# A change to a kernel

A Trainium2 kernel in raw Bass. Each change is traced through the code before it is run; then its result is given, and at the end why.

## The inputs

From the reference program:

~~~python
D_MODEL = 1024
BATCH = 1
SEQ = 1024
DEPTH = 1
DEC_BATCH = 1
DEC_SEQ = 64
PAST_LEN = 512
CHUNK = 64
Q_BLOCK = 128
MLA_HEADS = 8
MLA_NOPE = 64
MLA_ROPE = 32
MLA_V = 64
MLA_Q_RANK = 384
MLA_KV_RANK = 256
RET_HEADS = 4
RET_DK = 64
RET_DV = 64
SB_HEADS = 4
SB_DK = 64
SB_DV = 64
MIX_WIDTH = MLA_HEADS * MLA_V + RET_HEADS * RET_DV + SB_HEADS * SB_DV
IN_WIDTHS = (MLA_Q_RANK, MLA_KV_RANK, MLA_ROPE,
             RET_HEADS * RET_DK, RET_HEADS * RET_DK, RET_HEADS * RET_DV, RET_HEADS * RET_DV,
             SB_HEADS * SB_DK, SB_HEADS * SB_DK, SB_HEADS * SB_DV)
IN_COLS = sum(IN_WIDTHS)
D_FF = 2816
CONV_W = 3
ROPE_BASE = 10000.0
EPS = 1e-6
kernel_name = "hybrid_streaming_encoder_step"
~~~

The reference program's inputs, by name, type and shape:

~~~text
x_prompt: float32 [1, 1024, 1024]
x_sample: float32 [1, 64, 1024]
c_prompt: float32 [1, 1024]
c_sample: float32 [1, 1024]
cache_mla_latent: float32 [1, 1, 512, 256]
cache_mla_krope: float32 [1, 1, 512, 32]
cache_sb_k: float32 [1, 1, 512, 4, 64]
cache_sb_v: float32 [1, 1, 512, 4, 64]
state_ret: float32 [1, 1, 4, 64, 64]
state_ffn_conv: float32 [1, 1, 2, 2816]
w_in: float32 [1, 1024, 2464]
g_q_norm: float32 [1, 384]
w_uq: float32 [1, 384, 768]
g_kv_norm: float32 [1, 256]
w_ukv: float32 [1, 256, 1024]
g_ret_norm: float32 [1, 256]
w_o: float32 [1, 1024, 1024]
w_up: float32 [1, 1024, 5632]
conv_w: float32 [1, 3, 2816]
conv_b: float32 [1, 2816]
w_down: float32 [1, 2816, 1024]
g_norm1: float32 [1, 1024]
g_norm2: float32 [1, 1024]
w_ada: float32 [1, 1024, 6144]
b_ada: float32 [1, 6144]
g_final: float32 [1024]
~~~

## The kernel

This version passes the check below. Parts that the changes do not touch are left out, as marked.

~~~python
from contextlib import ExitStack
import numpy as np
import concourse.bass as bass
from concourse import mybir
F32 = mybir.dt.float32
F32R = mybir.dt.float32r
ALU = mybir.AluOpType
ACT = mybir.ActivationFunctionType
AX = mybir.AxisListType.X
P = 128
D = 1024
KT = D // P
LP, LS = 1024, 64
T = LP + LS
PAST = 512
NTILE = 9
ROWS = [P] * 8 + [LS]
CHUNKS = [(0, 364), (364, 726), (726, 1088)]
# ... lines 19 to 23 left out
IN_COLS = 2464
ZG = 308
NZG = IN_COLS // ZG
# ... lines 27 to 29 left out
EPS = 1e-6
NEG = -1e30
# ... lines 32 to 42 stand in the diff
    return [(a, b, 0)] if b <= LP else [(a, LP, 0), (LP, b, 1)]
def chunk_of(t, runs=CHUNKS):
    end = min(P * (t + 1), T)
    return next(c for c, (a, b) in enumerate(runs) if end <= b)
# ... lines 47 to 94 left out
VEC_A = [("b_ada", 48, 0), ("g_norm1", 8, 48), ("g_norm2", 8, 56), ("c_prompt", 8, 64), ("c_sample", 8, 72),
         ("g_q_norm", 3, 80)]
N_A = 83
VEC_B = [("conv_w", 66, 0), ("conv_b", 22, 66)]
N_B = 88
N_C = 44
# ... lines 101 to 103 left out
UNITS = [(n, kind, h) for n in range(NTILE) for kind, h in KINDS]
FF_SPARE = KT * T - (4 * T + 2 * (T + 4) + T + 2 + 2 * CW + 8 + 4 * NF + 9)
# ... lines 106 to 111 stand in the diff
    return (q % KT, q // KT) if isinstance(f, int) and f == NF - 1 else divmod(q, 3)
PROJ_DONE = [PROJ.index((KT - 1, c)) + 1 for c in range(3)]
def rows_of(n):
    return ROWS[SEQ[n]]
# ... lines 116 to 122 left out
    return sum(size for _, size, _ in key_blocks(n))
# ... lines 124 to 129 left out
        for kind in "MS":
# ... lines 131 to 149 left out
def read_a(m, s):
    return len(READ_A) * m + sum(x < s for x in READ_A)
def read_d(m, s):
    return len(READ_D) * m + sum(x < s for x in READ_D)
def build(nc, I, O, stop_after=None):
# ... lines 155 to 161 stand in the diff
            return ctx.enter_context(nc.semaphore(name))
        def sbuf(scope):
            return lambda name, shape, dt=F32: scope.enter_context(nc.sbuf_tensor(name, [P, *shape], dt))
        keep = sbuf(ctx)
        psum = ctx.enter_context(nc.psum_tensor("psum", [P, 8, 512], F32))
        bank = [psum[:, i, :] for i in range(8)]
        ident = keep("ident_sb", [P])
        ones = keep("ones", [P])
        vec_a = keep("vec_a", [N_A])
        vec_b = keep("vec_b", [N_B])
        vec_c = keep("vec_c", [N_C])
# ... lines 173 to 179 stand in the diff
        rb = s1("rb", [T])
        sq_hn = s1("sq_hn", [5 * CW])
        sums_x = s1("sums_x", [NTILE])
        rstd_x = s1("rstd_x", [NTILE])
        first_scope = ExitStack()
        ada_first = sbuf(first_scope)("ada_first", [ADA_A, 4, 2, AG])
        first_scope.close()
        h_hi = s1("h_hi", [KT, T], F32R)
        h_lo = s1("h_lo", [KT, T], F32R)
# ... lines 189 to 199 stand in the diff
        x_in = sbuf(x_scope)("x_in", [NTILE, D])
        x_scope.close()
        w_hi = s1("w_hi", [2, KT, ZG], F32R)
        w_lo = s1("w_lo", [2, KT, ZG], F32R)
# ... lines 204 to 233 left out
        sums = s3("sums", [2])
# ... lines 235 to 298 left out
        s_const = sem("vectors_loaded")
        s_x = [sem(f"x_loaded_{i}") for i in range(NTILE)]
        s_set = sem("memsets_done")
        s_xt = sem("x_transposed")
        s_xeD = sem("xT_first_half_written")
        s_xeA = sem("xT_second_half_written")
        s_vt = sem("vectors_transposed")
# ... lines 306 to 322 stand in the diff
        s_dg = sem("diagonals_written")
        s_sq = sem("squares_written")
        s_ms = sem("squares_summed")
        s_ln = sem("log_written")
        s_rb = sem("rstd_written")
        s_hn = sem("normed_written")
        s_hhi = sem("h_hi_written")
        s_h = sem("h_lo_written")
        s_raw = [sem(f"w_raw_loaded_{i}") for i in range(2)]
# ... lines 332 to 337 stand in the diff
        s_tab = sem("mixer_constants_loaded")
        s_cau = sem("causal_mask_loaded")
# ... lines 340 to 413 left out
        class Chain:
            def __init__(self, eng, s):
                self.eng, self.s, self.n = eng, s, 0
            def link(self, ins):
                self.n += 1
                ins.then_inc(self.s, 1)
                self.eng.wait_ge(self.s, self.n)
        w_in_v = I["w_in"].rearrange("(k p) n -> p k n", p=P)
        w_ada_v = I["w_ada"].rearrange("(k p) n -> p k n", p=P)
        n_const = len(VEC_A) + len(VEC_B) + 1
# ... lines 424 to 427 left out
        def _(sp):
            sp.dma_start(ident[:], I["ident"]).then_inc(s_id, 16)
            for t in range(4):
                sp.dma_start(x_in[:ROWS[t], t, :], x_rows(t)).then_inc(s_x[t], 16)
            for i, vecs in enumerate((VEC_A, VEC_B, [("state_ffn_conv", 44, 0)])):
                for name, rows, at in vecs:
                    sp.dma_start(vec_in[at:at + rows, i, :], I[name]).then_inc(s_const, 16)
            for t in range(4, NTILE):
                sp.dma_start(x_in[:ROWS[t], t, :], x_rows(t)).then_inc(s_x[t], 16)
            def load_first(g):
# ... lines 438 to 449 stand in the diff
            for g in range(ADA_A - 1):
                load_first(g)
# ... lines 452 to 469 stand in the diff
                                ("k_decay", k_decay)):
# ... lines 471 to 473 left out
                elif len(flat.shape) == 4:
                    flat = flat.rearrange("p a b c -> p (a b c)")
                sp.dma_start(flat, I[name]).then_inc(s_tab, 16)
            sp.dma_start(g_kv[:], I["g_kv_norm"].broadcast_to([P, KVR])).then_inc(s_tab, 16)
            sp.dma_start(g_ret[:], I["g_ret_norm"].broadcast_to([P, 256])).then_inc(s_tab, 16)
# ... lines 479 to 483 left out
                        .then_inc(s_tab, 16)
# ... lines 485 to 494 stand in the diff
                r, t = rows_of(m), SEQ[m]
# ... lines 496 to 513 left out
            for name, at in (("sb_k", O_SK), ("sb_v", O_SV)):
                for who, lo, hi in (("p", 0, LP), ("s", LP, T)):
                    sp.dma_start(O[f"{who}_{name}"].rearrange("a b t h d -> (a b t) (h d)"),
                                 z_dram[lo:hi, at:at + 256]).then_inc(s_out, 16)
# ... lines 518 to 585 left out
            with sp.Fori(0, NF // 2 - 1) as i:
                for half in range(2):
                    at = 10 + 6 * i + 3 * half
# ... lines 589 to 596 left out
            sp.dma_start(g_fin, I["g_final"].broadcast_to([P, D])).then_inc(s_gf, 16)
            def store_final(t):
                sp.wait_ge(s_fy, t + 1)
                dst = O["y_prompt"][0, P * t:P * t + P, :] if t < 8 else O["y_sample"][0]
                sp.dma_start(dst, y_out[:ROWS[t], t % FIN_SLOTS, :]).then_inc(s_yst[t % FIN_SLOTS], 16)
# ... lines 602 to 609 left out
            for i in range(FIN_SLOTS):
# ... lines 611 to 623 stand in the diff
                d = 2 * half
                def tab(a, n):
                    return table[:r, a:a + n].unsqueeze(1).broadcast_to([r, heads, n])
# ... lines 627 to 632 left out
            def front(m, s):
                r, slot = rows_of(m), m % 2
                if s == 0:
# ... lines 636 to 645 left out
                    pool.tensor_tensor(kd[:r], rqk[:r, 4:8, :],
                                       k_decay[:r, int(m == 0), :].unsqueeze(2).broadcast_to([r, H_RET, DH]),
                                       ALU.mult).then_inc(s_rot, 1)
                if s == 1:
# ... lines 650 to 653 left out
                    pool.tensor_scalar(eg[:r], eg[:r], 1.0, None, ALU.add).then_inc(s_g1, 1)
                    ch.link(pool.tensor_tensor(gate[:r], x, g_ret[:r], ALU.mult))
                if s == 2:
                    pool.wait_ge(s_g2, m + 1)
                    pool.tensor_tensor(gate[:r], gate[:r], eg[:r], ALU.mult).then_inc(s_gate, 1)
# ... lines 659 to 671 left out
        def _(act):
            act.preload_act_table_set("natural_log_exp_and_others")
            def copy_x(t):
                act.wait_ge(s_xt, 2 * t + 2)
# ... lines 676 to 707 stand in the diff
                    act.wait_ge(s_ms, NTILE + j - 1)
                act.activation(norm_bufs[1]["sq"][:, j % 2, :b - a], res[:, k, a:b], ACT.Square).then_inc(s_sq, 1)
            def rstd(c):
                a, b = CHUNKS[c]
# ... lines 712 to 715 left out
                act.activation(out, out, ACT.Exp, scale=-0.5).then_inc(s_rb, 1)
            def h_high(n, c):
                for k in range(KT):
                    j = NH[n] + 8 * c + k
                    act.wait_ge(s_hn, j + 1)
                    base = NORM_RUNS[n][c][0]
                    for a, b, which in split_run(*NORM_RUNS[n][c]):
                        last = act.activation(norm_bufs[n]["hi"][:, k, a:b],
                                              norm_bufs[n]["hn"][:, (8 * c + k) % 3, a - base:b - base],
                                              ACT.Identity, bias=mod[:, 24 * n + k, which:which + 1])
                    last.then_inc(s_hhi, 1)
            def split_w_in(g, slot):
                for half in range(2):
                    act.wait_ge(s_raw[half], 16 * (g + 1))
                    act.activation(w_hi[:, slot, 4 * half:4 * half + 4], w_raw[:, half], ACT.Copy)\
                        .then_inc(s_whi, 1)
            def copy_rstd(c):
                at, n = 3 * P * c, sum(ROWS[3 * c:3 * c + 3])
                act.wait_ge(s_ms, 3 * c + 3)
                act.activation(rb[:, at:at + n], bank[6][:, 0:n], ACT.Copy).then_inc(s_rb, 1)
# ... lines 736 to 751 left out
            x_chunk(0)
# ... lines 753 to 803 stand in the diff
            act.activation(kT[64:96, :, 512:1024], bank[4][0:32, :].unsqueeze(1).broadcast_to([32, H_MLA, 512]),
                           ACT.Copy).then_inc(s_cA, 1)
            def cache_copy(s):
                if s < 4:
                    act.wait_ge(s_cT, 4 + s)
                    act.activation(kT[0:64, 2 * s, 512:1024], bank[s][0:64, :], ACT.Copy).then_inc(s_cA, 1)
                elif s == 4:
                    act.wait_ge(s_cT, 8)
                    act.activation(v_mla[:, 4:6, :], psum[:, 4:6, :], ACT.Copy).then_inc(s_cA, 1)
# ... lines 813 to 862 left out
            def softmax_exp(i):
# ... lines 864 to 866 left out
                if j >= 3:
                    before = max(x for x in range(i) if UNITS[x][1] == "M" and count_units("M", x) == j - 3)
                    nb = len(key_blocks(UNITS[before][0]))
                    act.wait_ge(s_tr, PIECE_NO["M", before, (nb + 3) // 4 - 1] + 1)
# ... lines 871 to 874 left out
            def stick_log(i):
# ... lines 876 to 879 left out
                if j >= 2:
                    before = [x for x in range(i) if UNITS[x][1] == "S"][-2]
                    nb = len(key_blocks(UNITS[before][0]))
                    act.wait_ge(s_tr, PIECE_NO["S", before, (nb + 3) // 4 - 1] + 1)
# ... lines 884 to 891 left out
            def copy_piece(x):
                kind, i, j = x
# ... lines 894 to 896 left out
                if kind == "X":
# ... lines 898 to 901 left out
                    act.activation(out, src[:, :, :r], ACT.Copy).then_inc(s_pt, 1)
# ... lines 903 to 915 left out
            def split_hi(n3, raw, slot, first=False):
                act.wait_ge(s_wl[raw], 16 * n3 + 16)
                if not first:
# ... lines 919 to 925 left out
                    else:
                        act.wait_ge(s_up, 6 * (n3 - 4) + 3 * raw)
                act.activation(wt_hi[:, slot], wt_raw[:, raw], ACT.Copy).then_inc(s_wh, 1)
# ... lines 929 to 946 left out
            for c, (lo, hi) in enumerate(CHUNKS):
                for k in (0, 4):
                    act.activation(a_hi[:, k:k + 4, lo:hi], mix_raw[:, k:k + 4, lo:hi], ACT.Copy).then_inc(s_mhi, 1)
# ... lines 950 to 966 left out
            act.wait_ge(s_h, NH[1] + 24)
            def copy_a(f, slot, first=False):
                for c in range(3):
                    act.wait_ge(s_up, 2 * c + 1 if isinstance(f, int) and f == 0 else 6 * f + c + 1)
# ... lines 971 to 973 left out
                    for a, b, which in segments(c):
                        at = a + 2 + 2 * which
# ... lines 976 to 988 left out
            def u_high(f, slot, c, first=False):
# ... lines 990 to 993 left out
                act.activation(u_hi[:, slot, a:b], u_val[:, c % 2, :b - a], ACT.Copy).then_inc(s_uh, 1)
# ... lines 995 to 1025 left out
        @block.vector
        def _(dve):
# ... lines 1028 to 1041 stand in the diff
                                bank[2 * (t % 2)][:, :].rearrange("p (k n) -> p k n", k=4)[:, :, :ROWS[t]])\
                    .then_inc(s_xeD, 1)
            def diagonals(c):
                dve.wait_ge(s_id, 16)
                dve.wait_ge(s_rs1, c + 1)
                for t in range(3 * c, 3 * c + 3):
# ... lines 1048 to 1059 stand in the diff
                                  w_hi[:, slot, 4 * half:4 * half + 4].bitcast(F32), ALU.subtract)\
                    .then_inc(s_wlo, 1)
            for t in range(3):
                copy_x(t)
            dve.wait_ge(s_vt, 3)
            dve.tensor_copy(vec_a[:], bank[7][:, 0:N_A]).then_inc(s_vec, 1)
            dve.tensor_copy(vec_b[:], bank[7][:, 128:128 + N_B]).then_inc(s_vec, 1)
            dve.tensor_copy(vec_c[:], bank[7][:, 256:256 + N_C]).then_inc(s_vec, 1)
            dve.wait_ge(s_silu, 1)
            dve.tensor_scalar(silu_e[:], silu_e[:], 1.0, None, ALU.add).then_inc(s_silu, 1)
            dve.wait_ge(s_silu, 2)
            dve.reciprocal(silu_e[:], silu_e[:]).then_inc(s_silu, 1)
# ... lines 1072 to 1095 stand in the diff
                                         op0=ALU.add, op1=ALU.mult).then_inc(s_scale, 1)
            def normed(n, c, k):
# ... lines 1098 to 1104 stand in the diff
                for a, b, which in split_run(*NORM_RUNS[n][c]):
                    last = dve.scalar_tensor_tensor(out=bufs["hn"][:, (8 * c + k) % 3, a - base:b - base],
                                                    in0=bufs["x"][:, k, a:b], scalar=scale_n[:, n, k, which:which + 1],
                                                    in1=bufs["rb"][:, a:b], op0=ALU.mult, op1=ALU.mult)
                last.then_inc(s_hn, 1)
            def h_low(n, c, k):
# ... lines 1111 to 1120 left out
                last.then_inc(s_h, 1)
            def norm(n, chunks):
                order = [(c, k) for c in chunks for k in range(KT)]
                for i, (c, k) in enumerate(order):
                    normed(n, c, k)
# ... lines 1126 to 1162 stand in the diff
            dve.memset(state[:], 0.0).then_inc(s_init, 1)
            dve.memset(zero[:], 0.0).then_inc(s_init, 1)
            dve.wait_ge(s_cT, 3)
            dve.memset(rqT[:], 0.0).then_inc(s_init, 1)
            dve.wait_ge(s_tab, 16 * N_TAB)
            dve.wait_ge(s_cau, 16)
# ... lines 1169 to 1175 stand in the diff
            def cache_copy(s):
                if s < 4:
                    dve.wait_ge(s_cT, 4 + s)
                    dve.tensor_copy(kT[0:64, 2 * s + 1, 512:1024], bank[s][64:128, :]).then_inc(s_cD, 1)
                elif s == 5:
                    dve.wait_ge(s_cT, 9)
                    dve.tensor_copy(v_mla[:, 6:8, :], psum[:, 0:2, :]).then_inc(s_cD, 1)
            def front(m, s):
# ... lines 1184 to 1187 left out
                if s == 0:
# ... lines 1189 to 1193 left out
                    dve.scalar_tensor_tensor(out=lat[:r], in0=x[:, O_KV:O_KV + KVR], scalar=rs[:r, 1:2],
                                             in1=g_kv[:r], op0=ALU.mult, op1=ALU.mult).then_inc(s_lat, 1)
# ... lines 1196 to 1240 left out
                if s == 11:
                    dve.wait_ge(s_fD, read_d(m + 1, 0))
                    ch.link(dve.tensor_tensor(oc2[:r], oc[:r], oc[:r], ALU.mult))
                    dve.tensor_reduce(stat[:r, 1, :], oc2[:r], AX, ALU.add).then_inc(s_var, 1)
            def retention_out(m):
# ... lines 1246 to 1250 left out
                dve.tensor_tensor(mixtok[:r, m % 2, 512:768], oc[:r].rearrange("p h d -> p (h d)"), gate[:r],
                                  ALU.mult).then_inc(s_ret, 1)
# ... lines 1253 to 1282 left out
            def head_output(i):
                n, kind, h = UNITS[i]
# ... lines 1285 to 1349 left out
            def taps(f, slot):
                dve.wait_ge(s_cv, f + 1)
                dve.scalar_tensor_tensor(out=conv[:], in0=a_ext[:, slot, 1:T + 3], scalar=f_vec[:, slot, 1:2],
                                         in1=conv[:], op0=ALU.mult, op1=ALU.add).then_inc(s_c1, 1)
# ... lines 1354 to 1358 left out
                dve.scalar_tensor_tensor(out=conv[:], in0=a_ext[:, slot, 0:T + 2], scalar=f_vec[:, slot, 0:1],
                                         in1=conv[:], op0=ALU.mult, op1=ALU.add).then_inc(s_cs, 1)
            def gate_u(f, slot, c):
                dve.wait_ge(s_up, 2 * c + 2 if isinstance(f, int) and f == 0 else 6 * f + 4 + c)
# ... lines 1363 to 1372 left out
            def u_low(f, slot, c):
                a, b = CHUNKS[c]
                dve.wait_ge(s_uh, 3 * f + c + 1)
                dve.tensor_tensor(u_lo[:, slot, a:b], u_val[:, c % 2, :b - a], u_hi[:, slot, a:b].bitcast(F32),
                                  ALU.subtract).then_inc(s_ul, 1)
# ... lines 1378 to 1414 left out
            def final(t):
# ... lines 1416 to 1421 left out
                dve.scalar_tensor_tensor(out=y_out[:r, i], in0=psum[:r, 2 * i:2 * i + 2, :]
                                         .rearrange("p a b -> p (a b)"), scalar=fin[:r, i, 2:3], in1=g_fin[:r],
                                         op0=ALU.mult, op1=ALU.mult).then_inc(s_fy, 1)
# ... lines 1425 to 1427 left out
            dve.tensor_copy(conv_rows[0:88, :], bank[7][0:88, 0:P]).then_inc(s_cvc, 1)
            for t in range(NTILE):
# ... lines 1430 to 1443 stand in the diff
                    pe.wait_ge(s_xeD, t - 1)
                    pe.wait_ge(s_xeA, t - 1)
                for j in range(2):
                    for k in range(4):
                        last = pe.transpose(bank[2 * (t % 2) + j][:, P * k:P * k + ROWS[t]],
                                            x_in[:ROWS[t], t, P * (4 * j + k):P * (4 * j + k) + P],
                                            ident[:ROWS[t], :ROWS[t]])
                    last.then_inc(s_xt, 1)
            def spread_rstd(c):
                if c == 0:
                    pe.wait_ge(s_set, 3)
                else:
                    pe.wait_ge(s_rb, c)
                for t in range(3 * c, 3 * c + 3):
                    pe.wait_ge(s_dg, t + 1)
# ... lines 1459 to 1514 stand in the diff
            last.then_inc(s_cT, 1)
            for j in range(4):
                for k in range(2):
                    last = pe.transpose(bank[2 + k][:, P * j:P * j + P], c_sk[:, j, P * k:P * k + P], ident[:])
# ... lines 1519 to 1530 left out
            def cache_step(s):
                if s < 4:
# ... lines 1533 to 1536 left out
                        pe.wait_ge(s_cD, 1)
# ... lines 1538 to 1543 stand in the diff
                        at = 2 * (s - 4) + j
                        last = values(bank[4 + j if s == 4 else j], c_latT[:, :, P * at:P * at + P], P)
                    last.then_inc(s_cT, 1)
            def front(m, s):
                r, slot, b7 = rows_of(m), m % 2, bank[7]
# ... lines 1549 to 1557 stand in the diff
                    pe.wait_ge(s_zi[slot], 48 * (m // 2 + 1))
                    for j, at in enumerate((O_SQ, O_SQ + P, O_SK, O_SK + P)):
                        last = turn(j, x[:, at:at + P], P)
                elif s == 1:
# ... lines 1562 to 1607 left out
            def scores(i):
                n, kind, h = UNITS[i]
                r, slot, w = rows_of(n), n % 2, n_keys(n)
                first = key_blocks(n)[0][0]
# ... lines 1612 to 1630 left out
            def transposes(x):
                kind, i, j = x
# ... lines 1633 to 1644 left out
                else:
                    n = UNITS[i][0]
                    r, u = rows_of(n), count_units(kind, i)
                    pe.wait_ge(s_p if kind == "M" else s_w, u + 1)
                    src = prob[:r, u % 3, :] if kind == "M" else esb[:r, u % 2, :]
                    first = key_blocks(n)[0][0]
# ... lines 1651 to 1654 left out
            def weigh(i):
                n, kind, h = UNITS[i]
# ... lines 1657 to 1772 left out
def make(nc, outs):
    I = {n: nc.dram_tensor(f"in_{n}", s, F32, kind="ExternalInput").ap() for n, s in {**INS, **TABLES}.items()}
# ... lines 1775 to 1785 left out
~~~

## The check

Each version is built for the chip and then run in the instruction-level simulator with its race detector on. The run must end, and the outputs must be finite and agree with the reference within bounds. A version can fail by a data race, a semaphore race, a deadlock, NaN or inf, wrong values, a read of memory that it has not written, or a refusal by the build. The simulator fills memory that was never written with NaN and refuses most reads of bytes that still belong to an earlier tile.

## Change 1, to the kernel above

~~~diff
--- before.py
+++ after.py
@@ -32,11 +32,15 @@
 RAW_SLOTS, WT_SLOTS = 3, 6
 N_TAB = 11
 AG = 512
-NORM_RUNS = ([(0, 128), (128, 364), (364, 726), (726, 1088)], CHUNKS)
-NH = (0, KT * 4)
+NORM_RUNS = ([(0, 128), (128, 384), (384, 640), (640, 896), (896, 1088)], CHUNKS)
+NH = (0, KT * 5)
+X_RUNS = [(0, 384), (384, 768), (768, 1088)]
 ADA_A, ADA_G = 4, 12
 MLA_SCALE = float(QD) ** -0.5
 SB_SCALE = float(DH) ** -0.5
+def ada_pieces(g, t):
+    at = (-1, 1, 3, 5, 7)[:ADA_AT.get(g, 0)]
+    return [sum(ADA_AT.get(x, 0) for x in range(g)) + at.index(t)] if t in at else []
 def segments(c):
     return split_run(*CHUNKS[c])
 def split_run(a, b):
@@ -106,6 +110,8 @@
 T_LAG = {"M": 2, "S": 5}
 EARLY_SPLIT = 103
 MIX_STEP = 17
+ADA_AT = {1: 5, 2: 5, 3: 5, 4: 5, 5: 4, 6: 4, 7: 4}
+ADA_SUMS = {(2, 1): 0, (3, 1): 1, (4, 1): 2, (5, 1): 3, (5, 3): 4, (6, 1): 5, (7, 1): 6, (7, 8): 7}
 PROJ = [(d, c) for d in range(KT - 2) for c in range(3)] + [(d, c) for c in range(3) for d in (KT - 2, KT - 1)]
 FIN_SLOTS = 3
 def down_order(f, q):
@@ -155,7 +161,6 @@
     ctx = ExitStack()
     z_dram = nc.dram_tensor("z_scratch", (T, IN_COLS), F32, kind="Internal").ap()
     xT_dram = nc.dram_tensor("xT_scratch", (P, KT, T), F32, kind="Internal").ap()
-    mod_dram = nc.dram_tensor("mod_scratch", (4, AG * (ADA_G - ADA_A)), F32, kind="Internal").ap()
     mixT_dram = nc.dram_tensor("mixT_scratch", (P, KT, T), F32, kind="Internal").ap()
     with ctx:
         def sem(name):
@@ -173,7 +178,6 @@
         mod = keep("mod", [48, 2])
         scale_n = keep("scale_n", [2, KT, 2])
         eps = keep("eps", [1])
-        mod_rows = keep("mod_rows", [P])
         early = ExitStack()
         s1 = sbuf(early)
         xT = s1("xT", [KT, T])
@@ -189,11 +193,8 @@
         vec_in = s1("vec_in", [3, P])
         silu_c = s1("silu_c", [2, KT])
         silu_e = s1("silu_e", [2, KT])
-        c_parts = s1("c_parts", [KT, 4], F32R)
         ada_raw = s1("ada_raw", [4, 2, AG])
-        ada_hi = s1("ada_hi", [4, AG], F32R)
-        ada_lo = s1("ada_lo", [4, AG], F32R)
-        ada_row = s1("ada_row", [2, AG])
+        ada_acc = s1("ada_acc", [2, 2, AG])
         z_out = s1("z_out", [3, ZG])
         w_raw = s1("w_raw", [2, 4, ZG])
         x_scope = ExitStack()
@@ -306,17 +307,11 @@
         s_vec = sem("vectors_written")
         s_silu = sem("silu_steps")
         s_siluv = sem("silu_ready")
-        s_chi = sem("silu_high_written")
-        s_cpl = sem("silu_low_written")
         s_first = [sem(f"first_ada_loaded_{i}") for i in range(4 * ADA_A)]
         s_ada = [sem(f"ada_loaded_{i}") for i in range(4)]
-        s_ahi = sem("ada_hi_written")
-        s_alo = sem("ada_lo_written")
-        s_adamm = sem("ada_rows_multiplied")
-        s_row = sem("ada_row_copied")
-        s_rowst = sem("ada_row_stored")
-        s_modl = sem("mod_rows_loaded")
-        s_modt = sem("mod_rows_transposed")
+        s_fada = sem("first_ada_multiplied")
+        s_acc = sem("ada_products_summed")
+        s_asum = sem("ada_sums_multiplied")
         s_mod = sem("mod_written")
         s_scale = sem("norm_scales_written")
         s_rs1 = sem("x_rstd_ready")
@@ -332,6 +327,7 @@
         s_whi = sem("w_hi_written")
         s_wlo = sem("w_lo_written")
         s_z = sem("z_multiplied")
+        s_zc0 = sem("first_z_group_copied")
         s_zc = sem("z_copied")
         s_zst = [sem(f"z_stored_{i}") for i in range(3)]
         s_xst = sem("xT_stored")
@@ -438,12 +434,11 @@
                 for q in range(4):
                     sp.dma_start(ada_first[:, g, q], w_ada_v[:, 2 * q:2 * q + 2, AG * g:AG * g + AG])\
                         .then_inc(s_first[4 * g + q], 16)
-            def load_ada(g):
-                for q in range(4):
-                    if not (isinstance(g, int) and g == ADA_A):
-                        sp.wait_ge(s_alo, 8 * g + 2 * q - 6)
-                    sp.dma_start(ada_raw[:, q], w_ada_v[:, 2 * q:2 * q + 2, bass.ds(g * AG, AG)])\
-                        .then_inc(s_ada[q], 16)
+            def load_ada(p):
+                if p >= 4:
+                    sp.wait_ge(s_acc, 4 * (p - 3))
+                g, q = ADA_A + p // 4, p % 4
+                sp.dma_start(ada_raw[:, q], w_ada_v[:, 2 * q:2 * q + 2, AG * g:AG * g + AG]).then_inc(s_ada[q], 16)
             def load_w_in(g, half):
                 sp.dma_start(w_raw[:, half], w_in_v[:, 4 * half:4 * half + 4, bass.ds(g * ZG, ZG)])\
                     .then_inc(s_raw[half], 16)
@@ -452,18 +447,22 @@
             load_w_in(0, 0)
             load_w_in(0, 1)
             load_first(ADA_A - 1)
-            load_ada(ADA_A)
+            for half in range(2):
+                sp.wait_ge(s_wlo, half + 1)
+                load_w_in(1, half)
+            for p in range(4):
+                load_ada(p)
             sp.wait_ge(s_xeD, NTILE)
             sp.wait_ge(s_xeA, NTILE)
-            def group_loads(g):
-                for half in range(2):
-                    sp.wait_ge(s_wlo, 2 * g + half + 1)
-                    load_w_in(g + 1, half)
-                load_ada(g + 1 + ADA_A)
-            group_loads(0)
             sp.dma_start(xT_dram, xT[:]).then_inc(s_xst, 16)
-            with sp.Fori(1, NZG - 1) as g:
-                group_loads(g)
+            for g in range(NZG):
+                for t in range(-1, NTILE):
+                    for p in ada_pieces(g, t):
+                        if p + 4 < 4 * (ADA_G - ADA_A):
+                            load_ada(p + 4)
+                    if t in (2, 4) and g + 2 < NZG:
+                        sp.wait_ge(s_wlo, 2 * (g + 1) + t // 2)
+                        load_w_in(g + 2, t // 2 - 1)
             sp.wait_ge(s_xst, 16)
             sp.wait_ge(s_h, NH[1])
             for name, tile_ in (("decayT", decayT), ("q_decayT", q_decayT), ("state_decay", state_decay),
@@ -485,10 +484,8 @@
             sp.dma_start(c_lat[:], I["cache_mla_latent"].rearrange("(j p) c -> p j c", p=P)).then_inc(s_cache, 16)
             sp.dma_start(c_sk[:], I["cache_sb_k"].rearrange("(j p) c -> p j c", p=P)).then_inc(s_cache, 16)
             sp.dma_start(c_kr[:], I["cache_mla_krope"].rearrange("(j p) c -> p j c", p=P)).then_inc(s_cache, 16)
-            sp.wait_ge(s_rowst, 16 * (ADA_G - ADA_A))
-            sp.dma_start(mod_rows[:], mod_dram.rearrange("r (j p) -> (r j) p", p=P)).then_inc(s_modl, 16)
             sp.wait_ge(s_z, 9 * NZG)
-            sp.wait_ge(s_adamm, 8 * ADA_G)
+            sp.wait_ge(s_asum, ADA_G - ADA_A)
             for i in range(3):
                 sp.wait_ge(s_zst[i], 16 * 3 * NZG)
             def load_z(m):
@@ -611,13 +608,14 @@
                 sp.wait_ge(s_yst[i], 16 * len(range(i, NTILE, FIN_SLOTS)))
         @block.gpsimd
         def _(pool):
-            def store_z(g):
+            def store_z(g, copied, before):
                 for t in range(NTILE):
-                    pool.wait_ge(s_zc, 9 * g + t + 1)
+                    pool.wait_ge(copied, 9 * g + (t + 1 - 9 * before))
                     pool.dma_start(z_dram[P * t:P * t + ROWS[t], bass.ds(g * ZG, ZG)],
                                    z_out[:ROWS[t], t % 3, :]).then_inc(s_zst[t % 3], 16)
-            with pool.Fori(0, NZG) as g:
-                store_z(g)
+            store_z(0, s_zc0, 0)
+            with pool.Fori(1, NZG) as g:
+                store_z(g, s_zc, 1)
             ch = Chain(pool, s_chP)
             pool.wait_ge(s_tab, 16 * N_TAB)
             def rope(x, heads, half, table, out, r):
@@ -676,32 +674,6 @@
                 act.activation(xT[:, 4:8, P * t:P * t + ROWS[t]],
                                bank[2 * (t % 2) + 1][:, :].rearrange("p (k n) -> p k n", k=4)[:, :, :ROWS[t]],
                                ACT.Copy).then_inc(s_xeA, 1)
-            def ada_high(g, q):
-                early_g = isinstance(g, int) and g < ADA_A
-                if early_g:
-                    act.wait_ge(s_first[4 * g + q], 16)
-                else:
-                    act.wait_ge(s_ada[q], 16 * (g - ADA_A) + 16)
-                raw = ada_first[:, g, q] if early_g else ada_raw[:, q]
-                for k in (2 * q, 2 * q + 1):
-                    if not (isinstance(g, int) and g == 0 and k < 4):
-                        act.wait_ge(s_adamm, 8 * g + k - 3)
-                    act.activation(ada_hi[:, k % 4], raw[:, k % 2], ACT.Copy).then_inc(s_ahi, 1)
-            def copy_row(g, slot):
-                act.wait_ge(s_adamm, 8 * g + 8)
-                act.activation(ada_row[0:4, slot], bank[5][0:4, :], ACT.Copy).then_inc(s_row, 1)
-            def copy_row_a(g):
-                if g >= 2:
-                    act.wait_ge(s_modt, g - 1)
-                copy_row(g, g % 2)
-            def store_row(i, slot):
-                if isinstance(i, int) and i == 0:
-                    act.wait_ge(s_modt, ADA_A)
-                else:
-                    act.wait_ge(s_rowst, 16 * i)
-                copy_row(i + ADA_A, slot)
-                act.wait_ge(s_row, i + ADA_A + 1)
-                act.dma_start(mod_dram[:, bass.ds(i * AG, AG)], ada_row[0:4, slot]).then_inc(s_rowst, 16)
             def square(c, k, j):
                 a, b = CHUNKS[c]
                 if j >= 2:
@@ -753,51 +725,36 @@
             act.wait_ge(s_vec, 1)
             act.activation(silu_e[:], vec_a[:, 64:80].rearrange("p (c k) -> p c k", c=2), ACT.Exp, scale=-1.0)\
                 .then_inc(s_silu, 1)
-            act.wait_ge(s_siluv, 1)
-            act.activation(c_parts[:, :, 0:2], silu_c[:].rearrange("p c k -> p k c"), ACT.Copy).then_inc(s_chi, 1)
             x_chunk(1)
-            ada_high(0, 0)
-            ada_high(0, 1)
             x_chunk(2)
-            ada_high(0, 2)
-            ada_high(0, 3)
             copy_rstd(2)
-            for g in range(1, ADA_A):
-                ada_high(g, 0)
-                ada_high(g, 1)
-                copy_row_a(g - 1)
-                if g == ADA_A - 1:
-                    act.wait_ge(s_xt, 2 * NTILE)
-                    split_w_in(0, 0)
-                ada_high(g, 2)
-                ada_high(g, 3)
-            copy_row_a(ADA_A - 1)
-            for c in range(len(NORM_RUNS[0])):
-                h_high(0, c)
-                if c == 0:
-                    ada_high(ADA_A, 0)
-                    ada_high(ADA_A, 1)
-            def group(g, slot, first=False, last=False):
-                if not first:
-                    store_row(g - 1, 1 - slot)
-                    act.wait_ge(s_z, 9 * g)
-                    ada_high(g + ADA_A, 0)
-                if not last:
-                    split_w_in(g + 1, 1 - slot)
-                for q in range(2 if first else 1, 4):
-                    ada_high(g + ADA_A, q)
-            group(0, 0, first=True)
-            group(1, 1)
-            with act.Fori(1, 3) as i:
-                for s in range(2):
-                    group(2 * i + s, s)
-            group(NZG - 2, 0)
-            group(NZG - 1, 1, last=True)
-            store_row(NZG - 1, 1)
+            act.wait_ge(s_xt, 2 * NTILE)
+            split_w_in(0, 0)
+            def copy_z(t):
+                act.wait_ge(s_z, t + 1)
+                if t >= 3:
+                    act.wait_ge(s_zst[t % 3], 16 * (t // 3))
+                act.activation(z_out[:ROWS[t], t % 3, :], bank[t % 3][:ROWS[t], 0:ZG], ACT.Copy).then_inc(s_zc0, 1)
+            h_high(0, 0)
+            h_high(0, 1)
+            copy_z(0)
+            h_high(0, 2)
+            copy_z(1)
+            copy_z(2)
+            h_high(0, 3)
+            copy_z(3)
+            copy_z(4)
+            h_high(0, 4)
+            split_w_in(1, 1)
+            for t in range(5, NTILE):
+                copy_z(t)
+            for g in range(1, NZG - 1):
+                act.wait_ge(s_z, 9 * g)
+                split_w_in(g + 1, (g + 1) % 2)
             ch = Chain(act, s_chA)
             for i in range(3):
                 act.wait_ge(s_zst[i], 16 * 3 * NZG)
-            act.wait_ge(s_rowst, 16 * (ADA_G - ADA_A))
+            act.wait_ge(s_asum, ADA_G - ADA_A)
             act.wait_ge(s_cT, 1)
             act.activation(c_latT, psum[:, 0:2, :], ACT.Copy).then_inc(s_cA, 1)
             act.wait_ge(s_cT, 3)
@@ -1028,14 +985,11 @@
             dve.memset(ones[:], 1.0).then_inc(s_set, 1)
             dve.memset(eps[:], EPS).then_inc(s_set, 1)
             dve.memset(sums_x[:], 1.0).then_inc(s_set, 1)
-            def write_mod(n, parts, at, count):
-                out = mod[:, at:at + count, :]
-                dve.wait_ge(s_modt, ADA_A + n)
-                dve.tensor_tensor(out, parts[:, 0], vec_a[:, at:at + count].unsqueeze(2).broadcast_to([P, count, 2]),
-                                  ALU.add).then_inc(s_mod, 1)
-                dve.wait_ge(s_mod, 2 * n + 1)
-                dve.tensor_tensor(out, parts[:, 1], out, ALU.add).then_inc(s_mod, 1)
-                dve.wait_ge(s_mod, 2 * n + 2)
+            def write_mod(n, sums, at, count):
+                dve.tensor_tensor(mod[:, at:at + count, :], sums,
+                                  vec_a[:, at:at + count].unsqueeze(2).broadcast_to([P, count, 2]), ALU.add)\
+                    .then_inc(s_mod, 1)
+                dve.wait_ge(s_mod, n + 1)
             def copy_x(t):
                 dve.wait_ge(s_xt, 2 * t + 1)
                 dve.tensor_copy(xT[:, 0:4, P * t:P * t + ROWS[t]],
@@ -1048,12 +1002,21 @@
                     if c:
                         dve.wait_ge(s_ms, t - 2)
                     dve.tensor_scalar(diag[:, t % 3], ident[:], rstd_x[:, t:t + 1], None, ALU.mult).then_inc(s_dg, 1)
-            def ada_low(g, q):
-                raw = ada_first[:, g, q] if isinstance(g, int) and g < ADA_A else ada_raw[:, q]
+            def ada_sum(p):
+                g, q = divmod(p, 4)
+                dve.wait_ge(s_ada[q], 16 * (g + 1))
+                if q == 0 and g >= 2:
+                    dve.wait_ge(s_asum, g - 1)
                 for k in (2 * q, 2 * q + 1):
-                    dve.wait_ge(s_ahi, 8 * g + k + 1)
-                    dve.tensor_tensor(ada_lo[:, k % 4], raw[:, k % 2], ada_hi[:, k % 4].bitcast(F32),
-                                      ALU.subtract).then_inc(s_alo, 1)
+                    for c in range(2):
+                        total, w = ada_acc[:, g % 2, c], ada_raw[:, q, k % 2]
+                        if k == 0:
+                            ins = dve.tensor_scalar(total, w, silu_c[:, c, k:k + 1], None, ALU.mult)
+                        else:
+                            dve.wait_ge(s_acc, 16 * g + 2 * (k - 1) + c + 1)
+                            ins = dve.scalar_tensor_tensor(out=total, in0=w, scalar=silu_c[:, c, k:k + 1], in1=total,
+                                                           op0=ALU.mult, op1=ALU.add)
+                        ins.then_inc(s_acc, 1)
             def split_w_in(g, slot, half):
                 dve.wait_ge(s_whi, 2 * g + half + 1)
                 dve.tensor_tensor(w_lo[:, slot, 4 * half:4 * half + 4], w_raw[:, half],
@@ -1072,24 +1035,15 @@
             dve.wait_ge(s_silu, 3)
             dve.tensor_tensor(silu_c[:], silu_e[:], vec_a[:, 64:80].rearrange("p (c k) -> p c k", c=2), ALU.mult)\
                 .then_inc(s_siluv, 1)
-            dve.wait_ge(s_chi, 1)
-            dve.wait_ge(s_siluv, 1)
-            dve.tensor_tensor(c_parts[:, :, 2:4], silu_c[:].rearrange("p c k -> p k c"),
-                              c_parts[:, :, 0:2].bitcast(F32), ALU.subtract).then_inc(s_cpl, 1)
             diagonals(0)
             for t in range(3, 6):
                 copy_x(t)
             diagonals(1)
-            ada_low(0, 0)
-            ada_low(0, 1)
             for t in range(6, NTILE):
                 copy_x(t)
             diagonals(2)
-            for i in range(2, 4 * ADA_A):
-                ada_low(i // 4, i % 4)
-                if i == 4 * ADA_A - 3:
-                    split_w_in(0, 0, 0)
-                    split_w_in(0, 0, 1)
+            split_w_in(0, 0, 0)
+            split_w_in(0, 0, 1)
             def norm_scale(n):
                 dve.scalar_tensor_tensor(out=scale_n[:, n], in0=mod[:, 24 * n + 8:24 * n + 16, :], scalar=1.0,
                                          in1=vec_a[:, 48 + 8 * n:56 + 8 * n].unsqueeze(2).broadcast_to([P, KT, 2]),
@@ -1098,7 +1052,7 @@
                 bufs = norm_bufs[n]
                 j = NH[n] + 8 * c + k
                 if k == 0:
-                    dve.wait_ge(s_rb, 3 * n + next(i for i, x in enumerate(CHUNKS) if NORM_RUNS[n][c][1] <= x[1]) + 1)
+                    dve.wait_ge(s_rb, 3 * n + next(i for i, x in enumerate(CHUNKS if n else X_RUNS) if NORM_RUNS[n][c][1] <= x[1]) + 1)
                 if j >= 3:
                     dve.wait_ge(s_h, j - 2)
                 base = NORM_RUNS[n][c][0]
@@ -1126,37 +1080,29 @@
                     if i:
                         h_low(n, *order[i - 1])
                 h_low(n, *order[-1])
-            def z_group(g, slot, split_next=True, first=False):
-                if not first:
-                    ada_low(g + ADA_A, 0)
+            def z_group(g):
+                for p in ada_pieces(g, -1):
+                    ada_sum(p)
                 for t in range(NTILE):
                     dve.wait_ge(s_z, 9 * g + t + 1)
-                    if not first or t >= 3:
-                        dve.wait_ge(s_zst[t % 3], 48 * g + 16 * (t // 3))
+                    dve.wait_ge(s_zst[t % 3], 48 * g + 16 * (t // 3))
                     dve.tensor_copy(z_out[:ROWS[t], t % 3, :], bank[t % 3][:ROWS[t], 0:ZG]).then_inc(s_zc, 1)
-                    if first and t == 1:
-                        norm(0, [3])
-                    if t in (1, 3, 5) and not (first and t == 1):
-                        ada_low(g + ADA_A, (t + 1) // 2)
-                    if split_next and t in (2, 4):
-                        split_w_in(g + 1, 1 - slot, t // 2 - 1)
-            write_mod(0, bank[7][:, 384:448].rearrange("p (j s c) -> p s j c", s=2, c=2), 0, 16)
+                    for p in ada_pieces(g, t):
+                        ada_sum(p)
+                    if t in (2, 4) and g + 1 < NZG:
+                        split_w_in(g + 1, (g + 1) % 2, t // 2 - 1)
+            dve.wait_ge(s_fada, ADA_A)
+            write_mod(0, bank[5][:, 64:96].rearrange("p (j c) -> p j c", c=2), 0, 16)
             norm_scale(0)
             dve.wait_ge(s_scale, 1)
-            norm(0, [0])
-            ada_low(ADA_A, 0)
-            ada_low(ADA_A, 1)
-            norm(0, [1, 2])
-            z_group(0, 0, first=True)
-            with dve.Fori(0, 3) as i:
-                for s in range(2):
-                    z_group(2 * i + 1 + s, 1 - s)
-            z_group(NZG - 1, 1, split_next=False)
+            norm(0, range(len(NORM_RUNS[0])))
+            split_w_in(1, 1, 0)
+            split_w_in(1, 1, 1)
+            for g in range(1, NZG):
+                z_group(g)
             ch = Chain(dve, s_chD)
             dve.wait_ge(s_z, 9 * NZG)
-            dve.wait_ge(s_adamm, 8 * ADA_G)
-            dve.wait_ge(s_row, ADA_G)
-            dve.wait_ge(s_rowst, 16 * (ADA_G - ADA_A))
+            dve.wait_ge(s_asum, ADA_G - ADA_A)
             dve.wait_ge(s_xst, 16)
             for i in range(3):
                 dve.wait_ge(s_zst[i], 16 * 3 * NZG)
@@ -1169,7 +1115,7 @@
             for k in range(3):
                 last = dve.tensor_scalar(w_uq[:, k, :], w_uq[:, k, :], vec_a[:, 80 + k:81 + k], None, ALU.mult)
             last.then_inc(s_wuq, 1)
-            write_mod(1, bank[7][:, 0:P].rearrange("p (s c j) -> p s j c", s=2, c=2), 16, 32)
+            write_mod(1, bank[5][:, 0:64].rearrange("p (j c) -> p j c", c=2), 16, 32)
             norm_scale(1)
             dve.wait_ge(s_cT, 2)
             dve.tensor_copy(skT[:, :, 512:1024], psum[:, 2:4, :]).then_inc(s_cD, 1)
@@ -1430,14 +1376,25 @@
                 final(t)
         @block.tensor
         def _(pe):
-            def ada_piece(g, q):
-                if q == 0 and not (isinstance(g, int) and g == 0):
-                    pe.wait_ge(s_row, g)
-                for k in (2 * q, 2 * q + 1):
-                    pe.wait_ge(s_alo, 8 * g + k + 1)
-                    pe.matmul(bank[5][0:4, :], c_parts[:, k, :], ada_hi[:, k % 4, :], start=(k == 0), stop=False)
-                    pe.matmul(bank[5][0:4, :], c_parts[:, k, :], ada_lo[:, k % 4, :], start=False,
-                              stop=(k == KT - 1)).then_inc(s_adamm, 1)
+            def ada_first_group(g):
+                for q in range(4):
+                    pe.wait_ge(s_first[4 * g + q], 16)
+                for j in range(AG // P):
+                    at = 64 + 2 * (AG // P * g + j)
+                    for k in range(KT):
+                        last = pe.matmul(bank[5][:, at:at + 2], ada_first[:, g, k // 2, k % 2, P * j:P * j + P],
+                                         silu_c[:, :, k], start=(k == 0), stop=(k == KT - 1))
+                last.then_inc(s_fada, 1)
+            def ada_columns(g):
+                pe.wait_ge(s_acc, 16 * (g + 1))
+                if g == 0:
+                    pe.wait_ge(s_mod, 1)
+                for j in range(AG // P):
+                    for c in range(2):
+                        at = 2 * (AG // P * g + j) + c
+                        last = pe.matmul(bank[5][:, at:at + 1], ada_acc[:, g % 2, c, P * j:P * j + P], ones[:, 0:1],
+                                         start=True, stop=True)
+                last.then_inc(s_asum, 1)
             def x_transposes(t):
                 pe.wait_ge(s_x[t], 16)
                 if t >= 2:
@@ -1459,56 +1416,46 @@
                     pe.matmul(bank[6][:, P * (t % 3):P * (t % 3) + ROWS[t]], ones[:ROWS[t], :],
                               diag[:ROWS[t], t % 3, :ROWS[t]], start=True, stop=True).then_inc(s_ms, 1)
             pe.wait_ge(s_id, 16)
-            for c, tiles in enumerate(((0, 1, 2, 3), (4, 5, 6), (7, 8))):
-                for t in tiles:
-                    x_transposes(t)
-                    if t == 2:
-                        pe.wait_ge(s_const, 16 * n_const)
-                        for i, n in enumerate((N_A, N_B, N_C)):
-                            pe.transpose(bank[7][:, 128 * i:128 * i + n], vec_in[:n, i, :], ident[:n, :n])\
-                                .then_inc(s_vt, 1)
-                spread_rstd(c)
-                if c == 1:
-                    pe.wait_ge(s_cpl, 1)
-                    ada_piece(0, 0)
-                    ada_piece(0, 1)
-            def turn_row(g):
-                pe.wait_ge(s_row, g + 1)
-                for j in range(AG // P):
-                    at = 384 + 4 * (AG // P * g + j)
-                    last = pe.transpose(bank[7][:, at:at + 4], ada_row[0:4, g % 2, P * j:P * j + P], ident[0:4, 0:4])
-                last.then_inc(s_modt, 1)
-            for i in range(2, 4 * ADA_A):
-                ada_piece(i // 4, i % 4)
-                if i > 4 and i % 4 == 1:
-                    turn_row(i // 4 - 1)
-            turn_row(ADA_A - 1)
-            def z_group(g, slot, first=False):
+            for t in range(4):
+                x_transposes(t)
+                if t == 2:
+                    pe.wait_ge(s_const, 16 * n_const)
+                    for i, n in enumerate((N_A, N_B, N_C)):
+                        pe.transpose(bank[7][:, 128 * i:128 * i + n], vec_in[:n, i, :], ident[:n, :n])\
+                            .then_inc(s_vt, 1)
+            spread_rstd(0)
+            for t in range(4, NTILE):
+                x_transposes(t)
+            pe.wait_ge(s_siluv, 1)
+            ada_first_group(0)
+            spread_rstd(1)
+            ada_first_group(1)
+            spread_rstd(2)
+            ada_first_group(2)
+            ada_first_group(3)
+            def z_group(g):
+                slot = g % 2
                 pe.wait_ge(s_wlo, 2 * g + 2)
                 for t in range(NTILE):
                     r = ROWS[t]
-                    if first:
-                        pe.wait_ge(s_h, 8 * (chunk_of(t, NORM_RUNS[0]) + 1))
-                    if not first or t >= 3:
-                        pe.wait_ge(s_zc, 9 * g + t - 2)
+                    if 3 <= 9 * g + t < 12:
+                        pe.wait_ge(s_zc0, 9 * g + t - 2)
+                    elif g:
+                        pe.wait_ge(s_zc, 9 * (g - 1) + t - 2)
                     for k in range(KT):
+                        if g == 0:
+                            pe.wait_ge(s_h, 8 * chunk_of(t, NORM_RUNS[0]) + k + 1)
                         for m, (hh, ww) in enumerate(((h_hi, w_hi), (h_hi, w_lo), (h_lo, w_hi))):
                             last = pe.matmul(bank[t % 3][:r, 0:ZG], hh[:, k, P * t:P * t + r], ww[:, slot, k, :],
                                              start=(k == 0 and m == 0), stop=(k == KT - 1 and m == 2))
                     last.then_inc(s_z, 1)
-                    if t % 2:
-                        ada_piece(g + ADA_A, t // 2)
-            z_group(0, 0, first=True)
-            with pe.Fori(0, 3) as i:
-                for s in range(2):
-                    z_group(2 * i + 1 + s, 1 - s)
-            z_group(NZG - 1, 1)
+                    if (g, t) in ADA_SUMS:
+                        ada_columns(ADA_SUMS[g, t])
+            for g in range(NZG):
+                z_group(g)
             pe.wait_ge(s_cache, 48)
-            pe.wait_ge(s_zc, 9 * NZG)
-            pe.wait_ge(s_row, ADA_G)
+            pe.wait_ge(s_zc, 9 * (NZG - 1))
             pe.wait_ge(s_ln, 3)
-            pe.wait_ge(s_modl, 16)
-            pe.transpose(bank[7][:, 0:P], mod_rows[:], ident[:]).then_inc(s_modt, 1)
             for j in range(4):
                 for k in range(2):
                     last = pe.transpose(bank[k][:, P * j:P * j + P], c_lat[:, j, P * k:P * k + P], ident[:])
@@ -1538,6 +1485,7 @@
                     nope_keys(bank[s], s, c_latT, 512).then_inc(s_cT, 1)
                 elif s < 6:
                     pe.wait_ge(s_cA, 2 if s == 4 else 4)
+                    pe.wait_ge(s_mod, 2)
                     if s == 5:
                         pe.wait_ge(s_cD, 3)
                     for j in range(2):
@@ -1549,9 +1497,7 @@
                 x = z_in[:r, slot, :]
                 def turn(at, src, width):
                     return pe.transpose(b7[:width, P * at:P * at + r], src, ident[:r, :r])
-                if m == 0 and s == 0:
-                    pe.wait_ge(s_mod, 4)
-                else:
+                if m or s:
                     pe.wait_ge(s_fA, read_a(m, s))
                     pe.wait_ge(s_fD, read_d(m, s))
                 if s == 0:
~~~

### Trace

1. Inventory, in diff order.
- Constants: NORM_RUNS[0] becomes five runs, NH = (0, 40), X_RUNS added, `ada_pieces`, ADA_AT, ADA_SUMS.
- Storage: mod_dram, mod_rows, c_parts, ada_hi, ada_lo and ada_row go; ada_acc [2, 2, 512] F32 comes.
- Semaphores: s_chi, s_cpl, s_ahi, s_alo, s_adamm, s_row, s_rowst, s_modl, s_modt go; s_fada, s_acc, s_asum, s_zc0 come.
- SP: piecewise `load_ada(p)`, unrolled group loop, the mod_rows load removed.
- Pool: group 0 stores wait on s_zc0, later groups on s_zc.
- ACT: the ada work goes; `copy_z` of group 0 and unrolled splits come.
- DVE: one-step `write_mod`, `ada_sum`, a new z_group, X_RUNS in `normed`.
- PE: `ada_first_group`, `ada_columns`, reordered transposes, a wait on s_h for each k, s_mod wait moved from front(0,0) to cache_step 4 and 5.

2. Runs. Tile ends are 128..1088. `chunk_of` gives runs 0,1,1,2,2,3,3,4,4 for t = 0..8, and no tile straddles a run. The rstd copies cover X_RUNS: `copy_rstd(c)` starts at 384c. Ends 128 and 384 need s_rb 1, 640 needs 2, 896 and 1088 need 3. Run width is at most 256, narrower than before. `split_run(896, 1088)` yields the prompt and sample parts. The total of s_h for norm 0 is 40, which matches `sp.wait_ge(s_h, NH[1])`.

3. Pieces. ADA_AT sums to 5*4 + 4*3 = 32 = 8 groups x 4. `load_ada(p)` waits `s_acc >= 4 * (p - 3)`, and a piece makes 4 increments, so piece p-4 has been read before its slot q is refilled. Piece 4 waits 4, piece 31 waits 112. SP issues load p+4 where DVE sums p, after the first four. One load per s_ada[q] is in flight, so 16*(g+1) means landed.

4. `ada_sum` chain. k=1,c=0 waits 16g+1, the increment of k=0,c=0; k=7,c=1 waits 16g+14, the increment of k=6,c=1. Does DVE order its own silu_c write before reading it as a scalar, with `dve.wait_ge(s_siluv, 1)` gone? PE waits s_siluv before its first ada matmul, and DVE then waits `dve.wait_ge(s_fada, ADA_A)`. That carries the order.

5. Slot reuse of ada_acc and deadlock. Piece 8 falls at g=2,t=5 and waits s_asum 1, issued at PE (2,1). Piece 12 at (3,3) waits 2, issued at (3,1). Piece 16 at (4,1) waits 3, issued after z(4,1), whose s_z DVE has already needed. Piece 20 at (5,-1) waits 4, issued at (5,1): PE needs s_zc 34 and 35 of the 36 already reached, s_wlo 12 from DVE group 4, and s_acc 64 through piece 15. All precede piece 20. Piece 24 needs (5,3), piece 28 needs (6,1). PE (7,8) needs s_acc 128, piece 31 at (7,5). No cycle.

6. Bank 5. First groups write columns 64 + 2*(4g+j), so 64:96; the later ones write 0:64. `write_mod` views `(j c)`, which match. Each j finishes its eight matmuls before the next start. The Trainium skill's PSUM page says a `first_mm` matmul clears written-bits over the bank and leaves data, so finished columns survive. `ada_columns(0)` waits s_mod 1, after DVE has read 64:96; `write_mod(1)` follows s_asum 8. Cache step 4 writes banks 4 and 5 after s_mod 2, and there are now two s_mod increments in all. DVE reaches that write without needing step 4. The `tensor_tensor` has one PSUM input and is legal; the matmuls use F32 on both sides.

7. Overlays. ada_first shares space with h_hi and h_lo. DVE passes s_fada 4 before `normed`, and ACT writes h_hi only after s_hn, so the PE reads have ended. x_in shares space with w_hi and w_lo; ACT waits `s_xt >= 2 * NTILE` before the first split. At the end s_asum replaces s_row, s_rowst and s_adamm; it covers the PE reads of ada_acc. xT, rb and sq_hn still come first in the early scope, so the tables' offsets relative to them do not move. Space shrinks.

8. Group 0 of z. ACT runs h_high(0,1), then copy_z(0). z(0) needs s_h 8; the last h_low of run 0 follows normed(1,0), already fed. copy_z(1),(2) follow h_high(0,2), and run 1 ends after normed(2,0). copy_z(3),(4) follow h_high(0,3). copy_z(5..8) follow all runs. z(3) waits s_zc0 1. copy_z(3) waits s_zst[0] 16, which pool supplies from s_zc0 1.

9. Later groups. g=1,t=0: PE waits s_zc0 7, the copy of tile 6, the last in bank 0. t=2 waits 9; t=3 waits s_zc 1; g=7,t=8 waits s_zc 60. DVE at g=1,t=0 waits s_zst[0] 48, three stores. Pool at g=1,t=0 waits s_zc 1. ACT increments only s_zc0 and DVE only s_zc, so no count mixes writers.

10. w_in. SP loads group 1 after s_wlo 1 and 2; in loop g, loads of g+2 wait 2(g+1)+1 and +2. ACT writes slot (g+1)%2 after s_z 9g, PE's last read of it. DVE's split waits on s_whi. SP, ACT and DVE follow the same order, and group 6 splits group 7.

11. Start-up. PE now does transposes 4..8 before spread_rstd(1). Tile 8 needs s_xeD 7 and s_xeA 7, the copies of tile 6. DVE reaches copy_x(6) after diagonals(1), which needs s_ms 3 from spread_rstd(0) and s_rs1 2. On ACT, copy_x(6) belongs to the body of x_chunk, which is left out. If copy_rstd(1) stood before it, ACT would wait s_ms 6 and PE s_xeA 7 for ever. The printed lines do not show that order. After that, spread_rstd(1) waits s_rb 1, spread_rstd(2) s_rb 2, diagonals(2) s_ms 4.

12. front(0,0) loses its s_mod wait. Bank 7 now holds only the vector transposes. DVE copied those before s_siluv, which PE waits, so bank 7 is free. The remaining front steps are left out.

13. Forecast. No printed line shows a fault. The riskiest new access is the overlay of ada_first by h_hi, closed by `dve.wait_ge(s_fada, ADA_A)`; bank 5's reuse is closed by `pe.wait_ge(s_mod, 2)`. The unseen order in x_chunk leaves some chance of a hang. A pass is expected.

Verdict before the run: it passes the check (chance of passing: 77 in 100).

### Result

The version passed the check.

## Why change 1 passed

A near version failed with a semaphore race:

~~~text
SemaphoreRace: DVE (I-3279) increments semaphore 158:z_copied from 9 to 10 and is not ordered after Pool (I-13874)'s wait for it >= 8, which can be met by Activation (I-1004) (incremented it to 8) and also by this update: on hardware the wait may pass after either.
~~~

From that version to this one:

~~~diff
--- before.py
+++ after.py
@@ -328,4 +328,5 @@
         s_wlo = sem("w_lo_written")
         s_z = sem("z_multiplied")
+        s_zc0 = sem("first_z_group_copied")
         s_zc = sem("z_copied")
         s_zst = [sem(f"z_stored_{i}") for i in range(3)]
@@ -608,11 +609,12 @@
         @block.gpsimd
         def _(pool):
-            def store_z(g):
+            def store_z(g, copied, before):
                 for t in range(NTILE):
-                    pool.wait_ge(s_zc, 9 * g + t + 1)
+                    pool.wait_ge(copied, 9 * g + (t + 1 - 9 * before))
                     pool.dma_start(z_dram[P * t:P * t + ROWS[t], bass.ds(g * ZG, ZG)],
                                    z_out[:ROWS[t], t % 3, :]).then_inc(s_zst[t % 3], 16)
-            with pool.Fori(0, NZG) as g:
-                store_z(g)
+            store_z(0, s_zc0, 0)
+            with pool.Fori(1, NZG) as g:
+                store_z(g, s_zc, 1)
             ch = Chain(pool, s_chP)
             pool.wait_ge(s_tab, 16 * N_TAB)
@@ -733,5 +735,5 @@
                 if t >= 3:
                     act.wait_ge(s_zst[t % 3], 16 * (t // 3))
-                act.activation(z_out[:ROWS[t], t % 3, :], bank[t % 3][:ROWS[t], 0:ZG], ACT.Copy).then_inc(s_zc, 1)
+                act.activation(z_out[:ROWS[t], t % 3, :], bank[t % 3][:ROWS[t], 0:ZG], ACT.Copy).then_inc(s_zc0, 1)
             h_high(0, 0)
             h_high(0, 1)
@@ -1437,6 +1439,8 @@
                 for t in range(NTILE):
                     r = ROWS[t]
-                    if g or t >= 3:
-                        pe.wait_ge(s_zc, 9 * g + t - 2)
+                    if 3 <= 9 * g + t < 12:
+                        pe.wait_ge(s_zc0, 9 * g + t - 2)
+                    elif g:
+                        pe.wait_ge(s_zc, 9 * (g - 1) + t - 2)
                     for k in range(KT):
                         if g == 0:
@@ -1451,5 +1455,5 @@
                 z_group(g)
             pe.wait_ge(s_cache, 48)
-            pe.wait_ge(s_zc, 9 * NZG)
+            pe.wait_ge(s_zc, 9 * (NZG - 1))
             pe.wait_ge(s_ln, 3)
             for j in range(4):
~~~

The easiest place to break is the hand-over of group 0's copies from DVE to ACT: ACT now copies group 0 while DVE copies groups 1 to 7, and pool and PE count both. Separate counters keep it right. ACT increments only `s_zc0`, DVE only `s_zc`, and pool runs `store_z(0, s_zc0, 0)` before the loop on `s_zc`.

In the near version both engines incremented `s_zc`. The message says that Pool's wait for >= 8 can be met by Activation's increment to 8 and also by DVE's update, and that DVE's increment from 9 to 10 is not ordered after that wait. By the count, the wait is the one for tile 7 of group 0. DVE's first copy of group 1 waited for `s_z` 10 and for `s_zst[0]` 48, which covers only slot 0's stores, of tiles 0, 3 and 6. PE's tile 0 of group 1 waited for `s_zc` 7. Nothing there waits for ACT's copies of tiles 7 and 8, so DVE's increment could stand in for ACT's, and pool would store `z_out` slot 1 before tile 7 was in it (not run).

The rule behind the message: an increment that a wait did not count, and that could stand in for one it counted, must be ordered after that wait or after the increments that the wait counted. PE's waits split to match: `s_zc0` 7, 8, 9 for tiles 0 to 2 of group 1, `s_zc` 1 from tile 3, and 63 at the end.

On a chip. No chip run of this version is shown, and a pass in the simulator leaves that open.

The trace in hindsight. The forecast was right. Step 9 decided it: it recounts PE's switch (`s_zc0` 7 and 9, then `s_zc` 1, and 60 for the last tile) and closes the semaphore race with "no count mixes writers". Step 13 names the `ada_first` overlay as riskiest, and bank 5's reuse beside it; the near version broke at the copy counters instead.

Step 11 left one doubt open, resting on left-out lines: whether `copy_rstd(1)` stands before `copy_x(6)` in `x_chunk`. The pass shows that no such hang arose in the simulator. Step 12's other front steps also rested on left-out lines; the checker reported nothing there.

To carry over. When a change moves some of a counter's increments to another engine, check for each wait on that counter whether the other engine's later increment can arrive before the intended one; if nothing orders it after the wait or after the increments that the wait counts, either add such an order or use separate semaphores, with every waiter's count rebased.
